# A change to a kernel

A Trainium2 kernel in raw Bass. Each change is traced through the code before it is run; then its result is given, and at the end why.

## The inputs

From the reference program:

~~~python
D_MODEL = 1024
BATCH = 1
SEQ = 2048
DEPTH = 1
N_MIXERS = 4
BLOCK = 128
EPS = 1e-6
SB_HEADS = 16
SB_HEAD_DIM = D_MODEL // SB_HEADS
SB_WIDTH = SB_HEADS * SB_HEAD_DIM
GM_WIDTH = 2 * D_MODEL
GM_CHUNK = 128
GM_GROUPS = 16
CV_WIDTH = 2 * D_MODEL
CV_KERNEL = 31
FX_HEADS = 16
FX_HEAD_DIM = D_MODEL // FX_HEADS
FX_WIDTH = FX_HEADS * FX_HEAD_DIM
kernel_name = "hybrid_sb_gmlp_conv_fox_trunk"
_drawn_inputs = setup_inputs
def setup_inputs(seed: int = 0) -> dict:
    key = jax.random.key(seed)
    ks = iter(jax.random.split(key, 32))
    nA, nB, nC, nD = _layer_counts()
    f32 = jnp.float32
    def nrm(shape, scale):
        return jax.random.normal(next(ks), shape, f32) * scale
    def gain(n, width):
        return 1.0 + nrm((n, width), 0.02)
    d_in = D_MODEL ** -0.5
    return {
        "x": nrm((BATCH, SEQ, D_MODEL), 1.0),
        "a_norm": gain(nA, D_MODEL),
        "a_w_in": nrm((nA, D_MODEL, 4 * SB_WIDTH), d_in),
        "a_w_out": nrm((nA, SB_WIDTH, D_MODEL), SB_WIDTH ** -0.5),
        "b_norm": gain(nB, D_MODEL),
        "b_w_in": nrm((nB, D_MODEL, 3 * GM_WIDTH), d_in),
        "b_v_ln_g": gain(nB, GM_WIDTH),
        "b_v_ln_b": nrm((nB, GM_WIDTH), 0.02),
        "b_w_s": nrm((nB, GM_GROUPS, GM_CHUNK, GM_CHUNK), GM_CHUNK ** -0.5),
        "b_b_s": 1.0 + nrm((nB, GM_GROUPS, GM_CHUNK), 0.1),
        "b_w_out": nrm((nB, GM_WIDTH, D_MODEL), GM_WIDTH ** -0.5),
        "c_norm": gain(nC, D_MODEL),
        "c_w_in": nrm((nC, D_MODEL, 3 * CV_WIDTH), d_in),
        "c_conv_w": nrm((nC, CV_KERNEL, CV_WIDTH), CV_KERNEL ** -0.5),
        "c_conv_b": nrm((nC, CV_WIDTH), 0.02),
        "c_ln_g": gain(nC, CV_WIDTH),
        "c_ln_b": nrm((nC, CV_WIDTH), 0.02),
        "c_w_out": nrm((nC, CV_WIDTH, D_MODEL), CV_WIDTH ** -0.5),
        "d_norm": gain(nD, D_MODEL),
        "d_w_in": nrm((nD, D_MODEL, 4 * FX_WIDTH + FX_HEADS), d_in),
        "d_b_f": 3.0 + nrm((nD, FX_HEADS), 0.5),
        "d_w_out": nrm((nD, FX_WIDTH, D_MODEL), FX_WIDTH ** -0.5),
        "final_norm": 1.0 + nrm((D_MODEL,), 0.02),
    }
def setup_inputs(seed=0):
    import zlib
    import numpy as np
    out = dict(_drawn_inputs(seed))
    spreads = {}
    factors = {'a_norm': 4.658, 'final_norm': 2.825}
    for name, (base, spread) in spreads.items():
        noise = np.random.default_rng([zlib.crc32(name.encode()), seed]).standard_normal(out[name].shape)
        drawn = base * np.exp(spread * noise) if base else spread * noise
        out[name] = __import__('jax').numpy.asarray(drawn.astype(out[name].dtype))
    for name, factor in factors.items():
        out[name] = (out[name] * factor).astype(out[name].dtype)
    return out
~~~

## The kernel

This version passes the check below. Parts that the changes do not touch are left out, as marked.

~~~python
import concourse.bass as bass
from concourse import mybir
from contextlib import ExitStack
F32 = mybir.dt.float32
F32R = mybir.dt.float32r
BF16 = mybir.dt.bfloat16
ALU = mybir.AluOpType
ACT = mybir.ActivationFunctionType
P = 128
S = 2048
D = 1024
H = 16
DH = D // H
KT = D // P
NB = S // P
CH = 512
NC = S // CH
CB = CH // P
EPS = 1e-6
Z_SCALE = DH ** -0.5
HD = D // 2
HH = H // 2
GB = 2
GT = GB * P
SCRATCH = 1024
KB = 1024
AT_IDENT = SCRATCH + 128
AT_HT_HI = AT_IDENT + 512
AT_HT_LO = AT_HT_HI + 64 * KB
BASE = AT_HT_LO + 64 * KB
AT_W = [(BASE + 8 * KB * b, BASE + 8 * KB * b + 4 * KB) for b in range(2)]
AT_Y = BASE + 16 * KB
AT_X = BASE + 24 * KB
AT_U = BASE + 32 * KB
AT_RT = BASE + 56 * KB
AT_DV = BASE + 68 * KB
AT_OST = BASE + 80 * KB
AT_A = BASE + 84 * KB
AT_B = BASE + 86 * KB
AT_MASK = BASE + 88 * KB
AT_VT = BASE + 90 * KB
AT_SMALL = AT_VT + 512
AT_WV = [(BASE, BASE + 16 * KB), (BASE + 32 * KB, BASE + 48 * KB)]
AT_XT = [BASE + 64 * KB, BASE + 68 * KB, BASE + 72 * KB]
AT_XROW = [BASE + 76 * KB, BASE + 84 * KB]
AT_VST = AT_OST
AT_JUNK = BASE + 92 * KB
AT_VFIRST = AT_U + 16 * KB
AT_PAIR = BASE + 76 * KB
AT_WSTAGE = [(BASE + a * KB, BASE + b * KB) for a, b in ((16, 24), (20, 28), (84, 76))]
RW = len(AT_WSTAGE)
AT_WO_HI = AT_HT_HI
AT_WO_LO = AT_HT_LO
AT_SLOT = [(AT_HT_HI + 32 * KB, AT_HT_HI + 40 * KB, AT_HT_LO + 32 * KB),
           (AT_HT_HI + 48 * KB, AT_HT_HI + 56 * KB, AT_HT_LO + 48 * KB)]
AT_SLOT += [(BASE + at * KB, BASE + (at + 8) * KB, BASE + (at + 16) * KB) for at in (0, 24, 48)]
AT_XAGAIN = [AT_HT_LO + 40 * KB, AT_HT_LO + 44 * KB, BASE + 72 * KB, BASE + 76 * KB]
AT_NORM_ROW = AT_HT_LO + 56 * KB
AT_JUNK2 = AT_HT_LO + 60 * KB
AT_STAT2 = AT_HT_LO + 62 * KB
def place(nc, name, shape, dt, offset):
    return nc.alloc_sbuf_tensor_at(name, shape, dt, offset=offset)
def as_f32(ap):
    return ap.bitcast(F32)
QPM = 3 * KT
LAST_G = KT - 2
def column_tiles():
    tiles = []
    for i in range(KT):
        tiles += [("k", i), ("q", i)]
        if i >= 2:
            tiles.append(("g", i - 2))
    return tiles + [("g", i) for i in range(LAST_G, KT)]
def projection_groups():
    number = {tile: n for n, tile in enumerate(TILES)}
    order = []
    for i in range(KT):
        k, q = number["k", i], number["q", i]
        order += [(k, 0), (q, 0), (k, 1)] if i == 0 else [(k, 0), (k, 1), (q, 0)]
        order += [(k, 2), (k, 3), (q, 1), (q, 2), (q, 3)]
        if i >= 2:
            order += [(number["g", i - 2], c) for c in range(NC)]
    first, last = number["g", LAST_G], number["g", KT - 1]
    return order + [(first, 2), (first, 0), (last, 2), (last, 0), (first, 1), (last, 1), (first, 3), (last, 3)]
TILES = column_tiles()
GROUPS = projection_groups()
NT = len(TILES)
NG = len(GROUPS)
GROUP_OF = {(TILES[t][0], TILES[t][1], c): g for g, (t, c) in enumerate(GROUPS)}
FIRST_G = [min(g for g, (t, _) in enumerate(GROUPS) if t == n) for n in range(NT)]
FINAL_G = [max(g for g, (t, _) in enumerate(GROUPS) if t == n) for n in range(NT)]
def stores_through(g):
    return sum(16 if TILES[t][0] == "g" else 32 for t, _ in GROUPS[:g + 1])
GATES_STORED = stores_through(NG - 1)
def column_tile_index(tile):
    kind, pair = tile
    return {"q": 0, "k": KT, "g": 2 * KT}[kind] + pair
STEPS = [(h, c, j, r) for h in range(H) for c in range(NC) for j in range(c, NC) for r in range(CB)]
HS = len(STEPS) // H
NS = len(STEPS)
LEAD_SCORES = 9
LEAD_TURN = 2
LEAD_SCAN = 6
RU, RZ, RT, RO, RP = 3, 2, 3, 2, 2
TURN_AFTER = 4
BEFORE = 5
LEAD_FILL = 6
FILL_NUM, FILL_DEN = 6688, 2000
def filled(n):
    made = BEFORE * QPM + LEAD_FILL * min(n + 1 + LEAD_SCORES, LEAD_SCORES)
    return min(made + max(n + 1, 0) * FILL_NUM // FILL_DEN, NG * QPM)
def done_step(g):
    n = -LEAD_SCORES - 1
    while filled(n) < (g + 1) * QPM:
        n += 1
    return n
DONE = [done_step(g) for g in range(NG)]
LOAD_W = {DONE[FINAL_G[t - 2]] + 1: t for t in range(2, NT)}
HI_W = {n + 5: t for n, t in LOAD_W.items()}
LO_W = {n + 7: t for n, t in LOAD_W.items()}
GROUPS_DONE = {n: [g for g in range(BEFORE, NG) if DONE[g] == n] for n in range(-LEAD_SCORES, NS + 8)}
LOW_LAG = 3
MADE_LOW = {n: [g for g in range(BEFORE, NG) if DONE[g] + (LOW_LAG if BEFORE + 3 <= g < NG - 2 else 2) == n]
            for n in range(-LEAD_SCORES, NS + 12)}
WO_FROM = [DONE[GROUP_OF["g", KT - 1, c]] + 1 for c in range(2)]
WO_AT = {WO_FROM[k // (KT // 2)] + k % (KT // 2): k for k in range(KT)}
WO_HIGH_AT = {n + 6: k for n, k in WO_AT.items()}
def each_head(offsets):
    return {max(HS * h + at, -LEAD_SCORES): (h, j) for h in range(H) for j, at in enumerate(offsets) if h or j > 1}
PAIR_LOAD = each_head((-17, -14, -10, -3))
PAIR_DIF = each_head((-14, -11, -7, 0))
PAIR_HI = each_head((-12, -9, -5, 2))
PAIR_LO = each_head((-10, -7, -3, 4))
TG = S // GT
OUTM = GB * 2 * QPM
RG = len(AT_SLOT)
RX = len(AT_XAGAIN)
SHORT_FROM = DONE[GROUP_OF["g", KT - 1, 2]] + 1
LAST_K_FROM = NS - HS + 4 * CB + 3
REST_FROM = DONE[NG - 1] + 1
PIECE = 2
PIECES = KT // PIECE
PIECE_STEP = [SHORT_FROM + 8, SHORT_FROM + 11, SHORT_FROM + 14, LAST_K_FROM + 4] + [REST_FROM + at for at in (6, 7, 8, 10)]
LAST_PIECE_STEP = PIECE_STEP[-1] + 4
SUM_AT = {n: i for i, n in enumerate(PIECE_STEP)}
GATE_AT = {n + 2: i for i, n in enumerate(PIECE_STEP)}
LOW_AT = {n + 4: i for i, n in enumerate(PIECE_STEP)}
OUT_FROM = REST_FROM
OUT_FILL = 6
def out_filled(n):
    return min(max(n + 1 - OUT_FROM, 0) * OUT_FILL, OUTM)
def score_cols(m):
    _, c, j, r = STEPS[m]
    return r * P if j == c else 0
def sigma_block(m):
    _, c, j, r = STEPS[m]
    return CB - 1 - r if j == c else r
def turn_width(m):
    _, c, j, _ = STEPS[m]
    return (sigma_block(m) + 1) * P if j == c else CH
def chunk_end(m):
    h, c, j, r = STEPS[m]
    return NC * h + c if j == NC - 1 and r == CB - 1 else None
def inside(m):
    return 0 <= m < NS
CHAIN = 5
def rms_chain(nc, dve, chain, count, mean_sq, root, recip, tmp):
    def link(ins):
        nonlocal count
        ins.then_inc(chain, 1)
        count = count + 1
        dve.wait_ge(chain, count)
    link(nc.vector.reciprocal(recip, root))
    link(nc.vector.tensor_tensor(tmp, recip, recip, ALU.mult))
    link(nc.vector.tensor_tensor(tmp, tmp, mean_sq, ALU.mult))
    link(nc.vector.tensor_scalar(tmp, tmp, -0.5, 1.5, ALU.mult, ALU.add))
    link(nc.vector.tensor_tensor(recip, recip, tmp, ALU.mult))
    return count
def all_stages(nc, x, xT, a_norm, w_v, w_qkg, w_out, wo_low_parts, v_dram, qk_hi, qk_lo, g_dram, o_hi, o_lo,
                         final_norm, out):
    with ExitStack() as ctx:
        def sem(name):
            return ctx.enter_context(nc.semaphore(name))
        def sems(name, count):
            return [sem(f"{name}{n}") for n in range(count)]
# ... lines 186 to 199 left out
        scale = place(nc, "token_scale", [P, NB], F32, AT_SMALL + 32 + 256)
# ... lines 201 to 218 left out
        wo_hi = place(nc, "wo_hi", [P, KT, D], F32R, AT_WO_HI)
        wo_raw = place(nc, "wo_raw", [P, KT, D], F32, AT_WO_HI)
        wo_lo = place(nc, "wo_lo", [P, KT, D], F32R, AT_WO_LO)
# ... lines 222 to 224 left out
        oa = [place(nc, f"o_part_hi{n}", [P, KT, GT], F32, at[0]) for n, at in enumerate(AT_SLOT)]
        ob = [place(nc, f"o_part_lo{n}", [P, KT, GT], F32, at[1]) for n, at in enumerate(AT_SLOT)]
        gt = [place(nc, f"gate{n}", [P, KT, GT], F32, at[2]) for n, at in enumerate(AT_SLOT)]
        m_hi = [place(nc, f"gated_hi{n}", [P, KT, GT], F32R, at[1]) for n, at in enumerate(AT_SLOT)]
        m_lo = [place(nc, f"gated_lo{n}", [P, KT, GT], F32R, at[2]) for n, at in enumerate(AT_SLOT)]
        xy = [place(nc, f"x_again{n}", [P, D], F32, at) for n, at in enumerate(AT_XAGAIN)]
        norm_row = place(nc, "final_norm_row", [P, D], F32, AT_NORM_ROW)
        junk2 = place(nc, "square_junk2", [P, D], BF16, AT_JUNK2)
        stat2 = place(nc, "stat2", [P, RX, 4], F32, AT_STAT2)
        last_sum = place(nc, "last_block_sum", [P, 1], F32, AT_STAT2 + 128)
        def pb(name):
            return ctx.enter_context(nc.psum_tensor(name, [P, CH], F32))
        z_ps = [pb(f"z_ps{n}") for n in range(RZ)]
        t_ps = [pb(f"turn_ps{n}") for n in range(RT)]
        o_ps = pb("o_ps")
        p_ps = [pb(f"proj_ps{n}") for n in range(RP)]
        row_ps = z_ps + t_ps[:2]
        v_ps = p_ps + [t_ps[2], o_ps]
        y_ps = [p_ps, z_ps, t_ps[:2], [t_ps[2], o_ps]]
# ... lines 244 to 312 left out
        s_mlo = sem("gated_lo_ready")
        s_xy = sems("x_again_loaded", RX)
        s_nrow = sem("final_norm_loaded")
        s_y = sem("y_half_ready")
        s_res = sem("residual_half_added")
        s_ysq = sem("y_sum_squares")
        s_ymean = sem("y_mean_square")
        s_yroot = sem("y_root")
        s_ychain = sem("y_rms_chain")
        s_ylast = sem("last_sum_squares_added")
        s_out = sem("out_ready")
        s_stored = sems("out_stored", RX)
        s_laststored = sem("last_columns_stored")
        def block_of(s):
            return s // CB, slice((s % CB) * P, (s % CB + 1) * P)
        def piece_ks(i):
            k = i % PIECES * PIECE
            return slice(k, k + PIECE)
        def y_banks(n):
            return y_ps[max(n - 1, 0) % len(y_ps)]
        def quarter(q):
            return slice(2 * q, 2 * q + 2)
        def loads_of_xT(n):
            return n // 3 + (1 if n % 3 == 2 else 0)
        def v_stored(eng, v):
            eng.wait_ge(s_vout[v % 2], sum(32 if n % NB else 16 for n in range(v % 2, v + 1, 2)))
        def dv_free(eng, h, j):
            if h and j < NC - 1:
                eng.wait_ge(s_dvused, (NC - 1) * (h - 1) + j + 1)
            if h and j == NC - 1:
                eng.wait_ge(s_o, NC * h)
        with nc.Block() as block:
            @block.sync
            def _(sp):
                def load_x(s):
                    if s >= 2:
                        sp.wait_ge(s_sumsq, s - 1)
                    sp.dma_start(xrow[s % 2][:], x[s * P:(s + 1) * P, :]).then_inc(s_x[s % 2], 16)
                def load_xT(n):
                    if n >= 3:
                        sp.wait_ge(s_hlo, n - 2)
                    sp.dma_start(xt[n % 3][:], xT[n % NB]).then_inc(s_xT[n % 3], 16)
                def load_first(b, q):
                    sp.dma_start(xt[b][:, quarter(q), :], xT[b][:, quarter(q), :]).then_inc(s_xTq[b][q], 16)
                def load_wv_first(k):
                    sp.dma_start(wv_raw[0][:, k, :], w_v[0, :, k, :]).then_inc(s_wvraw[0][k], 16)
                def load_wv_second(q):
                    sp.dma_start(wv_raw[1][:, quarter(q), :], w_v[1, :, quarter(q), :]).then_inc(s_wvraw[1][q], 16)
                def load_pair(h, j):
                    d = NC * h + j
                    if d >= 2:
                        sp.wait_ge(s_dlo, d - 1)
                    blocks = slice(j * CB, (j + 1) * CB)
                    sp.dma_start(va[d % 2][:], v_dram[h, 0:P, blocks, :]).then_inc(s_va[d % 2], 16)
                    sp.dma_start(vb[d % 2][:], v_dram[h, 1:P + 1, blocks, :]).then_inc(s_va[d % 2], 16)
                def load_w(t):
                    if t >= 2:
                        sp.wait_ge(s_p, FINAL_G[t - 2] + 1)
                    sp.dma_start(w_raw[t % 2][:], w_qkg[column_tile_index(TILES[t])]).then_inc(s_wraw[t % 2], 16)
                def load_out_weight(k):
                    if k == 0:
                        sp.wait_ge(s_sumsq, NB)
                    if k >= RW:
                        sp.wait_ge(s_wost[k % RW], 16 * (k // RW))
                    sp.dma_start(stage_raw[k % RW][:], w_out[k * P:(k + 1) * P, :]).then_inc(s_woraw[k % RW], 16)
                def store_out_weight(k):
                    rows = slice(k * P, (k + 1) * P)
                    sp.wait_ge(s_wolo, k + 1)
                    sp.dma_start(wo_low_parts[rows, :], as_f32(stage_lo[k % RW][:])).then_inc(s_wost[k % RW], 16)
                def out_weights_stored(k):
                    for n in range(RW):
                        sp.wait_ge(s_wost[n], 16 * len(range(n, k + 1, RW)))
                def load_k(h, j):
                    sp.wait_ge(s_gst, stores_through(GROUP_OF["k", h // 2, j]))
                    if h:
                        sp.wait_ge(s_z, STEPS.index((h - 1, j, j, CB - 1)) + 1)
                    rows, cols = slice(D + h * DH, D + (h + 1) * DH), slice(j * CH, (j + 1) * CH)
                    sp.dma_start(as_f32(k_parts[0:DH, cols]), qk_hi[rows, cols]).then_inc(s_k[j], 16)
                    sp.dma_start(as_f32(k_parts[DH:P, cols]), qk_lo[rows, cols]).then_inc(s_k[j], 16)
                def load_q(h, c):
                    sp.wait_ge(s_gst, stores_through(GROUP_OF["q", h // 2, c]))
                    before = (h, c - 2) if c >= 2 else (h - 1, c + 2)
                    if before[0] >= 0:
                        sp.wait_ge(s_z, STEPS.index((*before, NC - 1, CB - 1)) + 1)
                    rows, cols = slice(h * DH, (h + 1) * DH), slice(c * CH, (c + 1) * CH)
                    for tile, top, bottom in ((q_parts, qk_hi, qk_lo), (q_swapped, qk_lo, qk_hi)):
                        sp.dma_start(as_f32(tile[c % 2][0:DH, :]), top[rows, cols]).then_inc(s_q[c % 2], 16)
                        sp.dma_start(as_f32(tile[c % 2][DH:P, :]), bottom[rows, cols]).then_inc(s_q[c % 2], 16)
                def chunk_stored(c):
                    sp.wait_ge(s_oout[c % RO], 32 * ((NC * (H - 1) + c) // RO + 1))
                def load_group(t, k, loaded):
                    rows, cols = slice(k.start * P, k.stop * P), slice(t * GT, (t + 1) * GT)
                    for tile, src in ((oa, o_hi), (ob, o_lo), (gt, g_dram)):
                        sp.dma_start(tile[t % RG][:, k, :], src[rows, cols].rearrange("(k p) t -> p k t", p=P)).then_inc(loaded, 16)
                def load_xy(b):
                    if b >= RX:
                        sp.wait_ge(s_stored[b % RX], 16 * (b // RX))
                    sp.dma_start(xy[b % RX][:], x[b * P:(b + 1) * P, :]).then_inc(s_xy[b % RX], 16)
# ... lines 411 to 457 left out
                for n in range(-LEAD_SCORES, NS):
# ... lines 459 to 483 left out
                    if n in WO_AT:
# ... lines 485 to 488 left out
                        sp.dma_start(wo_raw[:, k, :], w_out[rows, :]).then_inc(s_woagain[k], 16)
                        sp.dma_start(as_f32(wo_lo[:, k, :]), wo_low_parts[rows, :]).then_inc(s_wolow, 16)
                    if n == SHORT_FROM:
                        sp.wait_ge(s_p, GROUP_OF["g", KT - 1, 2] + 1)
# ... lines 493 to 503 left out
                    if n == REST_FROM:
                        sp.wait_ge(s_p, NG)
                        load_group(1, slice(0, KT), s_in[1])
                        sp.dma_start(norm_row[:], final_norm.rearrange("(a n) -> a n", a=1).to_broadcast([P, D])).then_inc(s_nrow, 16)
                    if n == NS - 2:
                        sp.wait_ge(s_z, NS)
                        sp.wait_ge(s_gst, GATES_STORED)
                        chunk_stored(1)
                        load_group(2, slice(0, KT), s_in[2])
                    if n == NS - 1:
                        sp.wait_ge(s_t, NS)
                        load_group(3, slice(0, KT), s_in[3])
                sp.wait_ge(s_o, H * NC)
# ... lines 517 to 519 left out
                load_group(4, slice(0, KT), s_in[4])
                for t in range(RG, TG):
                    chunk_stored(t // GB)
                    sp.wait_ge(s_y, 2 * GB * (t - RG + 1))
                    load_group(t, slice(0, KT), s_in[t % RG])
                    for b in range(GB):
                        load_xy(GB * (t - RG) + RX + b)
                for b in range(GB * (TG - RG) + RX, NB):
                    load_xy(b)
                for b in range(NB - RX, NB):
                    sp.wait_ge(s_stored[b % RX], 16 * (b // RX + 1))
                sp.wait_ge(s_laststored, 16)
            @block.gpsimd
            def _(pool):
                nc.gpsimd.memset(ident[:], 0.0).then_inc(s_ident, 1)
                pool.wait_ge(s_ident, 1)
                nc.gpsimd.affine_select(out=ident[:], in_=ident[:], compare_op=ALU.not_equal, fill=1.0, base=0,
                                        pattern=[[-1, P]], channel_multiplier=1).then_inc(s_ident, 1)
                nc.gpsimd.memset(unbroken[:], 1.0).then_inc(s_const, 1)
                pool.wait_ge(s_const, 1)
                nc.gpsimd.affine_select(out=unbroken[:], in_=unbroken[:], compare_op=ALU.is_ge, fill=0.0, base=0,
                                        pattern=[[-1, CH]], channel_multiplier=1).then_inc(s_const, 1)
                pool.wait_ge(s_norm, 16)
                for t in range(NT):
                    pool.wait_ge(s_wraw[t % 2], 16 * (t // 2 + 1))
                    for k in range(KT):
                        last = nc.gpsimd.tensor_scalar(w_raw[t % 2][:, k, :], w_raw[t % 2][:, k, :], norm_col[:, k:k + 1], None, ALU.mult)
                    last.then_inc(s_wnormed, 1)
            @block.tensor
            def _(pe):
                def turn_scale(s):
                    c, tok = block_of(s)
                    pe.wait_ge(s_chain, CHAIN * (s + 1))
                    nc.tensor.transpose(row_ps[c][:, tok], scale[:, s:s + 1].to_broadcast([P, P]), ident[:]).then_inc(s_row, 1)
                def products(v, ks):
                    f, (c, tok) = v // NB, block_of(v % NB)
                    for k in ks:
                        for n, (a, b) in enumerate(((hT_hi, wv_hi[f]), (hT_hi, wv_lo[f]), (hT_lo, wv_hi[f]))):
                            last = nc.tensor.matmul(v_ps[v % len(v_ps)][:], a[:, c, k, tok], b[:, k, :],
                                                    start=(k == 0 and n == 0), stop=(k == KT - 1 and n == 2))
                    return last
                for q in range(KT // 2):
                    for v in range(2):
# ... lines 563 to 570 left out
                        if q == KT // 2 - 1:
                            last.then_inc(s_v, 1)
                pe.wait_ge(s_ident, 2)
                for v in range(2, 2 * NB):
# ... lines 575 to 616 left out
                def turn(m):
                    _, c, j, _ = STEPS[m]
                    r = sigma_block(m)
                    unit = (m // CB) % RU
                    pe.wait_ge(s_r, m - m % CB + CB)
                    for t in range(turn_width(m) // P):
                        lo = t * P if j == c else 0
                        last = nc.tensor.transpose(t_ps[m % RT][:, t * P:(t + 1) * P],
                                                   u_t[unit][t][:, r * P - lo:(r + 1) * P - lo], ident[:])
                    last.then_inc(s_t, 1)
                def weigh(m):
                    h, c, j, r = STEPS[m]
                    w = turn_width(m)
                    if c == 0 and r == 0:
                        pe.wait_ge(s_dlo, NC * h + j + 1)
                    begin, end = j == c and r == 0, j == NC - 1 and r == CB - 1
                    if begin and NC * h + c:
                        pe.wait_ge(s_ost, NC * h + c)
                    pe.wait_ge(s_lo, m + 1)
                    weights = dv_head[:, j * CB + sigma_block(m), :]
                    nc.tensor.matmul(o_ps[:, 0:w], weights, rt_hi[m % RT][:, 0:w], start=begin, stop=False)
                    last = nc.tensor.matmul(o_ps[:, 0:w], weights, rt_lo[m % RT][:, 0:w], start=False, stop=end)
                    if end:
                        last.then_inc(s_o, 1)
                    elif j == c and r == CB - 1:
                        last.then_inc(s_dvused, 1)
                def put_out(start, stop):
                    for i in range(start, stop):
                        t, half, m = i // OUTM, i // QPM, i % QPM
                        n, f, k = half // 2, half % 2, m // 3
                        if i == 0:
                            pe.wait_ge(s_woparts, KT)
                            pe.wait_ge(s_wolow, 16 * KT)
                            pe.wait_ge(s_plo, NG - 1)
                        if i == QPM:
                            pe.wait_ge(s_plo, NG)
                        if half == 0 and m % (3 * PIECE) == 0:
                            pe.wait_ge(s_plow, k // PIECE + 1)
                        if i == OUTM:
                            pe.wait_ge(s_plow, 2 * PIECES)
                        if t >= 2 and i % OUTM == 0:
                            pe.wait_ge(s_mlo, t - 1)
                        if m == 0 and n == 1:
                            pe.wait_ge(s_res, f + 1)
                        if m == 0 and n >= len(y_ps) + 1:
                            pe.wait_ge(s_res, 2 * (n - len(y_ps)) + f + 1)
                        a, b = ((m_hi, wo_hi), (m_hi, wo_lo), (m_lo, wo_hi))[m % 3]
                        tok = slice(n % GB * P, (n % GB + 1) * P)
                        last = nc.tensor.matmul(y_banks(n)[f][:], a[t % RG][:, k, tok], b[:, k, f * CH:(f + 1) * CH],
                                                start=(m == 0), stop=(m == QPM - 1))
                        if m == QPM - 1:
                            last.then_inc(s_y, 1)
                project(0, filled(-LEAD_SCORES - 1))
                pe.wait_ge(s_vfirst, 16)
                for k in range(KT):
                    last = nc.tensor.transpose(t_ps[2][:, k * NB:(k + 1) * NB], v_first[:, k * P:(k + 1) * P], ident[0:NB, 0:NB])
                last.then_inc(s_vturned, 1)
                for n in range(-LEAD_SCORES, NS):
                    if inside(n + LEAD_SCORES):
                        scores(n + LEAD_SCORES)
                    if inside(n + LEAD_TURN):
                        if n + LEAD_TURN == RT - 1:
                            pe.wait_ge(s_vT, 1)
                        turn(n + LEAD_TURN)
                    project(filled(n - 1), filled(n))
                    put_out(out_filled(n - 1), out_filled(n))
                    if inside(n):
                        weigh(n)
                pe.wait_ge(s_u, NS)
                pe.wait_ge(s_ost, H * NC)
                put_out(out_filled(NS - 1), TG * OUTM)
            @block.scalar
            def _(act):
                def square(s):
                    act.wait_ge(s_x[s % 2], 16 * (s // 2 + 1))
                    if s:
                        act.wait_ge(s_sumsq, s)
                    nc.scalar.activation(junk[:], xrow[s % 2][:], ACT.Square, accum_out=stat[:, s, 0:1]).then_inc(s_sumsq, 1)
                def root(s):
                    act.wait_ge(s_mean, s + 1)
                    nc.scalar.activation(stat[:, s, 2:3], stat[:, s, 1:2], ACT.Sqrt).then_inc(s_root, 1)
                def h_hi(n):
                    c, tok = block_of(n % NB)
                    if n < NB:
                        act.wait_ge(s_xT[n % 3], 16 * loads_of_xT(n))
                    else:
                        act.wait_ge(s_scaled, n - NB + 1)
                        act.wait_ge(s_v, n + 1)
                    nc.scalar.activation(hT_hi[:, c, :, tok], xt[n % 3][:], ACT.Copy).then_inc(s_hhi, 1)
                def first_hi(b, q):
                    c, tok = block_of(b)
                    act.wait_ge(s_xTq[b][q], 16)
                    nc.scalar.activation(hT_hi[:, c, quarter(q), tok], xt[b][:, quarter(q), :],
                                         ACT.Copy).then_inc(s_hhi if q == KT // 2 - 1 else s_qhi, 1)
                def wv_high(f, k):
                    act.wait_ge(s_wvraw[f][k if f == 0 else k // 2], 16)
                    nc.scalar.activation(wv_hi[f][:, k, :], wv_raw[f][:, k, :], ACT.Copy, scale=norm_col[:, k:k + 1]).then_inc(s_wvhi, 1)
                def empty_v(v):
                    f, t = v // NB, v % NB
# ... lines 716 to 718 left out
                    act.wait_ge(s_chain, CHAIN * (t + 1))
                    nc.scalar.activation(vst[v % 2][:], v_ps[v % len(v_ps)][:], ACT.Copy, scale=scale[:, t:t + 1]).then_inc(s_vst, 1)
                    act.wait_ge(s_vst, v + 1)
                    heads = slice(f * HH, (f + 1) * HH)
# ... lines 723 to 726 left out
                def dv_hi(h, j):
                    d = NC * h + j
                    act.wait_ge(s_dif, d + 1)
                    dv_free(act, h, j)
                    nc.scalar.activation(dv_head[:, j * CB:(j + 1) * CB, 0:DH], va[d % 2][:], ACT.Copy).then_inc(s_dhi, 1)
                def weight_hi(t):
                    act.wait_ge(s_wnormed, t + 1)
                    nc.scalar.activation(w_hi[t % 2][:], w_raw[t % 2][:], ACT.Copy).then_inc(s_whi, 1)
                def made_high(g):
                    kind = TILES[GROUPS[g][0]][0]
                    act.wait_ge(s_p, g + 1)
                    if g:
                        act.wait_ge(s_gst, stores_through(g - 1))
                    if kind == "g":
                        nc.scalar.activation(as_f32(made_hi[:]), p_ps[g % RP][:], ACT.Sigmoid).then_inc(s_phi, 1)
                    else:
                        nc.scalar.activation(made_hi[:], p_ps[g % RP][:], ACT.Copy).then_inc(s_phi, 1)
# ... lines 744 to 754 left out
                def out_weight_hi(k):
                    act.wait_ge(s_woraw[k % RW], 16 * (k // RW + 1))
                    nc.scalar.activation(stage_hi[k % RW][:], stage_raw[k % RW][:], ACT.Copy).then_inc(s_wohi, 1)
                def out_weight_high(k):
                    act.wait_ge(s_woagain[k], 16)
                    nc.scalar.activation(wo_hi[:, k, :], wo_raw[:, k, :], ACT.Copy).then_inc(s_woparts, 1)
                def stick(m):
                    w = CH - score_cols(m)
                    act.wait_ge(s_z, m + 1)
                    nc.scalar.activation(u_t[(m // CB) % RU][STEPS[m][3]][:, 0:w], z_ps[m % RZ][:, 0:w],
                                         ACT.Sigmoid, scale=-Z_SCALE).then_inc(s_u, 1)
                def hi(m):
                    w = turn_width(m)
                    act.wait_ge(s_t, m + 1)
                    nc.scalar.activation(rt_hi[m % RT][:, 0:w], t_ps[m % RT][:, 0:w], ACT.Copy).then_inc(s_hi, 1)
                def empty(e):
                    act.wait_ge(s_o, e + 1)
                    if e >= RO:
                        act.wait_ge(s_oout[e % RO], 32 * (e // RO))
                    nc.scalar.activation(o_st[e % RO][:], o_ps[:], ACT.Copy).then_inc(s_ost, 1)
                def store_o(e):
                    h, c = e // NC, e % NC
                    rows, cols = slice(h * DH, (h + 1) * DH), slice(c * CH, (c + 1) * CH)
                    act.wait_ge(s_ost, e + 1)
                    act.dma_start(o_hi[rows, cols], o_st[e % RO][0:DH, :]).then_inc(s_oout[e % RO], 16)
                    act.dma_start(o_lo[rows, cols], o_st[e % RO][DH:P, :]).then_inc(s_oout[e % RO], 16)
                def piece_start(i):
                    t, k = i // PIECES, piece_ks(i)
                    act.wait_ge(s_psum, i + 1)
                    for j in range(k.start, k.stop):
                        for b in range(GB):
                            part = oa[t][:, j, b * P:(b + 1) * P]
                            first = t * GB + b
                            last = nc.scalar.activation(part, part, ACT.Identity, bias=vT[:, j, first:first + 1])
                    last.then_inc(s_pstart, 1)
                def piece_high(i):
                    t, k = i // PIECES, piece_ks(i)
                    act.wait_ge(s_pgated, i + 1)
                    nc.scalar.activation(m_hi[t][:, k, :], oa[t][:, k, :], ACT.Copy).then_inc(s_phigh, 1)
                def gated_high(t):
                    act.wait_ge(s_gated, t - 1)
                    nc.scalar.activation(m_hi[t % RG][:], oa[t % RG][:], ACT.Copy).then_inc(s_mhi, 1)
                def y_root(n):
                    act.wait_ge(s_ymean, n + 1)
                    nc.scalar.activation(stat2[:, n % RX, 2:3], stat2[:, n % RX, 1:2], ACT.Sqrt).then_inc(s_yroot, 1)
                def finish(n):
                    act.wait_ge(s_res, 2 * n + 2)
                    if n:
                        act.wait_ge(s_ysq, n)
                    nc.scalar.activation(junk2[:], xy[n % RX][:], ACT.Square, accum_out=stat2[:, n % RX, 0:1]).then_inc(s_ysq, 1)
                    y_root(n)
                    act.wait_ge(s_out, n + 1)
                    act.dma_start(out[n * P:(n + 1) * P, :], xy[n % RX][:]).then_inc(s_stored[n % RX], 16)
                def finish_last(n):
                    act.wait_ge(s_res, 2 * n + 1)
                    act.wait_ge(s_ysq, n)
                    nc.scalar.activation(junk2[:, 0:CH], xy[n % RX][:, 0:CH], ACT.Square, accum_out=last_sum[:]).then_inc(s_ysq, 1)
                    act.wait_ge(s_res, 2 * n + 2)
                    nc.scalar.activation(junk2[:, CH:D], xy[n % RX][:, CH:D], ACT.Square,
                                         accum_out=stat2[:, n % RX, 0:1]).then_inc(s_ysq, 1)
                    y_root(n)
                    for f in range(2):
                        cols = slice(f * CH, (f + 1) * CH)
                        act.wait_ge(s_out, n + 1 + f)
                        act.dma_start(out[n * P:(n + 1) * P, cols], xy[n % RX][:, cols]).then_inc(
                            s_stored[n % RX] if f == 0 else s_laststored, 16)
                act.wait_ge(s_zero, 1)
                nc.scalar.activation(zeros[:], none[:], ACT.Sqrt).then_inc(s_zero, 1)
                act.wait_ge(s_norm, 16)
                for q in range(KT // 2):
                    for b in range(2):
                        wv_high(0, 2 * q + b)
                        first_hi(b, q)
                h_hi(2)
                square(0)
# ... lines 830 to 883 left out
                    if n in WO_HIGH_AT:
                        out_weight_high(WO_HIGH_AT[n])
                for t in range(1, TG):
                    if t + 1 < TG:
                        gated_high(t + 1)
                    for b in range(GB):
                        finish(GB * (t - 1) + b)
                for n in range(GB * (TG - 1), NB - 1):
                    finish(n)
                finish_last(NB - 1)
            @block.vector
            def _(dve):
                def mean(s):
                    dve.wait_ge(s_sumsq, s + 1)
                    nc.vector.tensor_scalar(stat[:, s, 1:2], stat[:, s, 0:1], 1.0 / D, EPS, ALU.mult, ALU.add).then_inc(s_mean, 1)
                def chain(s):
                    dve.wait_ge(s_root, s + 1)
                    rms_chain(nc, dve, s_chain, CHAIN * s, stat[:, s, 1:2], stat[:, s, 2:3], scale[:, s:s + 1], stat[:, s, 3:4])
                def scaled(s):
                    n = NB + s
                    c, tok = block_of(s)
                    dve.wait_ge(s_xT[n % 3], 16 * loads_of_xT(n))
                    dve.wait_ge(s_row, s + 1)
                    row = row_ps[c][:, tok].unsqueeze(1).to_broadcast([P, KT, P])
                    nc.vector.tensor_tensor(xt[n % 3][:], xt[n % 3][:], row, ALU.mult).then_inc(s_scaled, 1)
                def h_lo(n):
                    c, tok = block_of(n % NB)
                    dve.wait_ge(s_hhi, n + 1)
                    nc.vector.tensor_tensor(hT_lo[:, c, :, tok], xt[n % 3][:], as_f32(hT_hi[:, c, :, tok]),
                                            ALU.subtract).then_inc(s_hlo, 1)
                def first_lo(b, q):
                    c, tok = block_of(b)
                    last = q == KT // 2 - 1
                    dve.wait_ge(s_hhi if last else s_qhi, b + 1 if last else 2 * q + b + 1)
                    nc.vector.tensor_tensor(hT_lo[:, c, quarter(q), tok], xt[b][:, quarter(q), :],
                                            as_f32(hT_hi[:, c, quarter(q), tok]), ALU.subtract).then_inc(s_hlo if last else s_qlo, 1)
                def wv_low(f, k):
                    dve.wait_ge(s_wvhi, KT * f + k + 1)
                    nc.vector.scalar_tensor_tensor(wv_lo[f][:, k, :], wv_raw[f][:, k, :], norm_col[:, k:k + 1],
                                                   as_f32(wv_hi[f][:, k, :]), ALU.mult, ALU.subtract).then_inc(s_wvlo, 1)
                def dif(h, j):
                    d = NC * h + j
                    dve.wait_ge(s_va[d % 2], 32 * (d // 2 + 1))
                    nc.vector.tensor_tensor(va[d % 2][:], vb[d % 2][:], va[d % 2][:], ALU.subtract).then_inc(s_dif, 1)
                def dv_low(h, j):
                    d = NC * h + j
                    dve.wait_ge(s_dhi, d + 1)
                    blocks = slice(j * CB, (j + 1) * CB)
                    nc.vector.tensor_tensor(dv_head[:, blocks, DH:P], va[d % 2][:], as_f32(dv_head[:, blocks, 0:DH]),
                                            ALU.subtract).then_inc(s_dlo, 1)
                def out_weight_lo(k):
                    dve.wait_ge(s_wohi, k + 1)
                    nc.vector.tensor_tensor(stage_lo[k % RW][:], stage_raw[k % RW][:], as_f32(stage_hi[k % RW][:]),
                                            ALU.subtract).then_inc(s_wolo, 1)
                def weight_lo(t):
                    dve.wait_ge(s_whi, t + 1)
                    nc.vector.tensor_tensor(w_lo[t % 2][:], w_raw[t % 2][:], as_f32(w_hi[t % 2][:]), ALU.subtract).then_inc(s_wlo, 1)
                def made_low(g):
                    kind = TILES[GROUPS[g][0]][0]
                    dve.wait_ge(s_phi, g + 1)
                    if kind == "g":
                        nc.vector.tensor_tensor(as_f32(made_lo[:]), p_ps[g % RP][:], as_f32(made_hi[:]), ALU.mult).then_inc(s_plo, 1)
                    else:
                        nc.vector.tensor_tensor(made_lo[:], p_ps[g % RP][:], as_f32(made_hi[:]), ALU.subtract).then_inc(s_plo, 1)
                def scan(m):
# ... lines 949 to 956 left out
                    dve.wait_ge(s_u, m + 1)
                    nc.vector.tensor_tensor_scan(u, u, other, start, ALU.mult, op).then_inc(s_r, 1)
                def lo(m):
                    w = turn_width(m)
                    dve.wait_ge(s_hi, m + 1)
                    nc.vector.tensor_tensor(rt_lo[m % RT][:, 0:w], t_ps[m % RT][:, 0:w],
                                            as_f32(rt_hi[m % RT][:, 0:w]), ALU.subtract).then_inc(s_lo, 1)
                def piece_sum(i):
                    t, k = i // PIECES, piece_ks(i)
                    dve.wait_ge(s_in[t], 48)
                    if i == PIECES - 1:
                        dve.wait_ge(s_first, 48)
                    nc.vector.tensor_tensor(oa[t][:, k, :], oa[t][:, k, :], ob[t][:, k, :], ALU.add).then_inc(s_psum, 1)
                def piece_gate(i):
                    t, k = i // PIECES, piece_ks(i)
                    dve.wait_ge(s_pstart, i + 1)
                    nc.vector.tensor_tensor(oa[t][:, k, :], oa[t][:, k, :], gt[t][:, k, :], ALU.mult).then_inc(s_pgated, 1)
                def piece_low(i):
                    t, k = i // PIECES, piece_ks(i)
                    dve.wait_ge(s_phigh, i + 1)
                    nc.vector.tensor_tensor(m_lo[t][:, k, :], oa[t][:, k, :], as_f32(m_hi[t][:, k, :]), ALU.subtract).then_inc(s_plow, 1)
                def group_start(t):
                    dve.wait_ge(s_in[t % RG], 48 * (t // RG + 1))
                    nc.vector.tensor_tensor(oa[t % RG][:], oa[t % RG][:], ob[t % RG][:], ALU.add).then_inc(s_sum, 1)
                    dve.wait_ge(s_sum, t - 1)
                    blocks = oa[t % RG][:].rearrange("p k (b t) -> p k b t", t=P)
                    start_v = vT[:, :, t * GB:(t + 1) * GB].unsqueeze(3).to_broadcast([P, KT, GB, P])
                    nc.vector.tensor_tensor(blocks, blocks, start_v, ALU.add).then_inc(s_start, 1)
                def gated(t):
                    dve.wait_ge(s_start, t - 1)
                    nc.vector.tensor_tensor(oa[t % RG][:], oa[t % RG][:], gt[t % RG][:], ALU.mult).then_inc(s_gated, 1)
                def gated_low(t):
                    dve.wait_ge(s_mhi, t - 1)
                    nc.vector.tensor_tensor(m_lo[t % RG][:], oa[t % RG][:], as_f32(m_hi[t % RG][:]), ALU.subtract).then_inc(s_mlo, 1)
                def residual(n, f):
                    if f == 0:
                        dve.wait_ge(s_xy[n % RX], 16 * (n // RX + 1))
                    dve.wait_ge(s_y, 2 * n + f + 1)
                    cols = slice(f * CH, (f + 1) * CH)
                    nc.vector.tensor_tensor(xy[n % RX][:, cols], y_banks(n)[f][:], xy[n % RX][:, cols], ALU.add).then_inc(s_res, 1)
                def norm_block(n, parts=1):
                    st = stat2[:, n % RX]
                    dve.wait_ge(s_ysq, n + parts)
                    if parts == 2:
                        nc.vector.tensor_tensor(st[:, 0:1], st[:, 0:1], last_sum[:], ALU.add).then_inc(s_ylast, 1)
                        dve.wait_ge(s_ylast, 1)
                    nc.vector.tensor_scalar(st[:, 1:2], st[:, 0:1], 1.0 / D, EPS, ALU.mult, ALU.add).then_inc(s_ymean, 1)
                    dve.wait_ge(s_yroot, n + 1)
                    rms_chain(nc, dve, s_ychain, CHAIN * n, st[:, 1:2], st[:, 2:3], st[:, 3:4], st[:, 0:1])
                    for f in range(parts):
                        cols = slice(f * D // parts, (f + 1) * D // parts)
                        nc.vector.scalar_tensor_tensor(xy[n % RX][:, cols], xy[n % RX][:, cols], st[:, 3:4], norm_row[:, cols],
                                                       ALU.mult, ALU.mult).then_inc(s_out, 1)
                nc.vector.memset(none[:], 0.0).then_inc(s_zero, 1)
                for q in range(KT // 2):
                    for b in range(2):
                        wv_low(0, 2 * q + b)
                        first_lo(b, q)
                h_lo(2)
                mean(0)
                chain(0)
                for s in range(3, NB + 2):
# ... lines 1019 to 1068 left out
                        group_start(t + 1)
                        gated(t + 1)
                    for n in range(GB * (t - 1), GB * t):
                        if n:
                            residual(n, 0)
                            residual(n, 1)
                        norm_block(n)
                        if n % GB == 0 and t + 1 < TG:
                            gated_low(t + 1)
                for n in range(GB * (TG - 1), NB):
                    residual(n, 0)
                    residual(n, 1)
                    norm_block(n, parts=1 if n < NB - 1 else 2)
def stick_breaking_layer(nc, x, xT, a_norm, w_v, w_qkg, w_out, final_norm, out):
    def scratch(name, shape, dt):
        return nc.dram_tensor(name, shape, dt, kind="Internal").ap()
    v_dram = scratch("v_rows", [H, P + 1, NB, DH], F32)
    qk_hi = scratch("qk_hi_cols", [2 * D, S], F32)
    qk_lo = scratch("qk_lo_cols", [2 * D, S], F32)
    g_dram = scratch("gate_cols", [D, S], F32)
    o_hi = scratch("o_hi_cols", [D, S], F32)
    o_lo = scratch("o_lo_cols", [D, S], F32)
    wo_low_parts = scratch("w_out_lo_rows", [D, D], F32)
    all_stages(nc, x, xT, a_norm, w_v, w_qkg, w_out, wo_low_parts, v_dram, qk_hi, qk_lo, g_dram, o_hi, o_lo, final_norm, out)
def kernel(**inputs):
# ... lines 1094 to 1110 left out
    args = [nc.dram_tensor(name, a.shape, mybir.dt.from_np(a.dtype), kind="ExternalInput").ap() for name, a in arrays.items()]
    out = nc.dram_tensor("out", (S, D), F32, kind="ExternalOutput").ap()
# ... lines 1113 to 1116 left out
~~~

## The check

Each version is built for the chip and then run in the instruction-level simulator with its race detector on. The run must end, and the outputs must be finite and agree with the reference within bounds. A version can fail by a data race, a semaphore race, a deadlock, NaN or inf, wrong values, a read of memory that it has not written, or a refusal by the build. The simulator fills memory that was never written with NaN and refuses most reads of bytes that still belong to an earlier tile.

## Change 1, to the kernel above

~~~diff
--- before.py
+++ after.py
@@ -231,7 +231,7 @@
         norm_row = place(nc, "final_norm_row", [P, D], F32, AT_NORM_ROW)
         junk2 = place(nc, "square_junk2", [P, D], BF16, AT_JUNK2)
         stat2 = place(nc, "stat2", [P, RX, 4], F32, AT_STAT2)
-        last_sum = place(nc, "last_block_sum", [P, 1], F32, AT_STAT2 + 128)
+        last_sums = place(nc, "last_block_sums", [P, 4], F32, AT_STAT2 + 128)
         def pb(name):
             return ctx.enter_context(nc.psum_tensor(name, [P, CH], F32))
         z_ps = [pb(f"z_ps{n}") for n in range(RZ)]
@@ -319,10 +319,14 @@
         s_ymean = sem("y_mean_square")
         s_yroot = sem("y_root")
         s_ychain = sem("y_rms_chain")
-        s_ylast = sem("last_sum_squares_added")
+        s_ylast = sem("last_first_squares_added")
+        s_yfactor = sem("last_factor")
+        s_scaledy = sem("last_columns_times_norm")
         s_out = sem("out_ready")
         s_stored = sems("out_stored", RX)
         s_laststored = sem("last_columns_stored")
+        LAST = NB - 1
+        LAST_PARTS = [slice(0, CH), slice(CH, CH + CH // 2), slice(CH + CH // 2, D)]
         def block_of(s):
             return s // CB, slice((s % CB) * P, (s % CB + 1) * P)
         def piece_ks(i):
@@ -526,6 +530,8 @@
                         load_xy(GB * (t - RG) + RX + b)
                 for b in range(GB * (TG - RG) + RX, NB):
                     load_xy(b)
+                sp.wait_ge(s_out, LAST + 2)
+                sp.dma_start(out[LAST * P:(LAST + 1) * P, CH:D], xy[(LAST + 1) % RX][:, CH:D]).then_inc(s_laststored, 16)
                 for b in range(NB - RX, NB):
                     sp.wait_ge(s_stored[b % RX], 16 * (b // RX + 1))
                 sp.wait_ge(s_laststored, 16)
@@ -684,7 +690,15 @@
                         weigh(n)
                 pe.wait_ge(s_u, NS)
                 pe.wait_ge(s_ost, H * NC)
-                put_out(out_filled(NS - 1), TG * OUTM)
+                put_out(out_filled(NS - 1), TG * OUTM - QPM)
+                pe.wait_ge(s_res, 2 * (LAST - len(y_ps)) + 2)
+                for cols in LAST_PARTS[1:]:
+                    for k in range(KT):
+                        for n, (a, b) in enumerate(((m_hi, wo_hi), (m_hi, wo_lo), (m_lo, wo_hi))):
+                            last = nc.tensor.matmul(y_banks(LAST)[1][:, cols.start - CH:cols.stop - CH],
+                                                    a[(TG - 1) % RG][:, k, (GB - 1) * P:GB * P], b[:, k, cols],
+                                                    start=(k == 0 and n == 0), stop=(k == KT - 1 and n == 2))
+                    last.then_inc(s_y, 1)
             @block.scalar
             def _(act):
                 def square(s):
@@ -805,19 +819,15 @@
                     y_root(n)
                     act.wait_ge(s_out, n + 1)
                     act.dma_start(out[n * P:(n + 1) * P, :], xy[n % RX][:]).then_inc(s_stored[n % RX], 16)
-                def finish_last(n):
-                    act.wait_ge(s_res, 2 * n + 1)
-                    act.wait_ge(s_ysq, n)
-                    nc.scalar.activation(junk2[:, 0:CH], xy[n % RX][:, 0:CH], ACT.Square, accum_out=last_sum[:]).then_inc(s_ysq, 1)
-                    act.wait_ge(s_res, 2 * n + 2)
-                    nc.scalar.activation(junk2[:, CH:D], xy[n % RX][:, CH:D], ACT.Square,
-                                         accum_out=stat2[:, n % RX, 0:1]).then_inc(s_ysq, 1)
-                    y_root(n)
-                    for f in range(2):
-                        cols = slice(f * CH, (f + 1) * CH)
-                        act.wait_ge(s_out, n + 1 + f)
-                        act.dma_start(out[n * P:(n + 1) * P, cols], xy[n % RX][:, cols]).then_inc(
-                            s_stored[n % RX] if f == 0 else s_laststored, 16)
+                def finish_last():
+                    for f, cols in enumerate(LAST_PARTS):
+                        act.wait_ge(s_res, 2 * LAST + f + 1)
+                        act.wait_ge(s_ysq, LAST + f)
+                        nc.scalar.activation(junk2[:, cols], xy[LAST % RX][:, cols], ACT.Square, scale=D ** -0.5,
+                                             accum_out=last_sums[:, f:f + 1]).then_inc(s_ysq, 1)
+                    y_root(LAST)
+                    act.wait_ge(s_out, LAST + 1)
+                    act.dma_start(out[LAST * P:(LAST + 1) * P, 0:CH], xy[(LAST + 1) % RX][:, 0:CH]).then_inc(s_stored[LAST % RX], 16)
                 act.wait_ge(s_zero, 1)
                 nc.scalar.activation(zeros[:], none[:], ACT.Sqrt).then_inc(s_zero, 1)
                 act.wait_ge(s_norm, 16)
@@ -890,7 +900,7 @@
                         finish(GB * (t - 1) + b)
                 for n in range(GB * (TG - 1), NB - 1):
                     finish(n)
-                finish_last(NB - 1)
+                finish_last()
             @block.vector
             def _(dve):
                 def mean(s):
@@ -994,19 +1004,43 @@
                     dve.wait_ge(s_y, 2 * n + f + 1)
                     cols = slice(f * CH, (f + 1) * CH)
                     nc.vector.tensor_tensor(xy[n % RX][:, cols], y_banks(n)[f][:], xy[n % RX][:, cols], ALU.add).then_inc(s_res, 1)
-                def norm_block(n, parts=1):
+                def norm_block(n):
                     st = stat2[:, n % RX]
-                    dve.wait_ge(s_ysq, n + parts)
-                    if parts == 2:
-                        nc.vector.tensor_tensor(st[:, 0:1], st[:, 0:1], last_sum[:], ALU.add).then_inc(s_ylast, 1)
-                        dve.wait_ge(s_ylast, 1)
+                    dve.wait_ge(s_ysq, n + 1)
                     nc.vector.tensor_scalar(st[:, 1:2], st[:, 0:1], 1.0 / D, EPS, ALU.mult, ALU.add).then_inc(s_ymean, 1)
                     dve.wait_ge(s_yroot, n + 1)
                     rms_chain(nc, dve, s_ychain, CHAIN * n, st[:, 1:2], st[:, 2:3], st[:, 3:4], st[:, 0:1])
-                    for f in range(parts):
-                        cols = slice(f * D // parts, (f + 1) * D // parts)
-                        nc.vector.scalar_tensor_tensor(xy[n % RX][:, cols], xy[n % RX][:, cols], st[:, 3:4], norm_row[:, cols],
-                                                       ALU.mult, ALU.mult).then_inc(s_out, 1)
+                    nc.vector.scalar_tensor_tensor(xy[n % RX][:], xy[n % RX][:], st[:, 3:4], norm_row[:], ALU.mult, ALU.mult).then_inc(s_out, 1)
+                def last_block():
+                    here, scaled_y = xy[LAST % RX], xy[(LAST + 1) % RX]
+                    st = stat2[:, LAST % RX]
+                    dve.wait_ge(s_stored[(LAST + 1) % RX], 16 * ((LAST - RX + 1) // RX + 1))
+                    for f, cols in enumerate(LAST_PARTS):
+                        bank = y_banks(LAST)[min(f, 1)]
+                        at = cols.start - min(f, 1) * CH
+                        dve.wait_ge(s_y, 2 * LAST + f + 1)
+                        nc.vector.tensor_tensor(here[:, cols], bank[:, at:at + cols.stop - cols.start], here[:, cols], ALU.add).then_inc(s_res, 1)
+                        dve.wait_ge(s_res, 2 * LAST + f + 1)
+                        nc.vector.tensor_tensor(scaled_y[:, cols], here[:, cols], norm_row[:, cols], ALU.mult).then_inc(s_scaledy, 1)
+                        if f == 1:
+                            dve.wait_ge(s_ysq, LAST + 2)
+                            nc.vector.tensor_tensor(last_sums[:, 3:4], last_sums[:, 0:1], last_sums[:, 1:2], ALU.add).then_inc(s_ylast, 1)
+                            dve.wait_ge(s_ylast, 1)
+                            nc.vector.tensor_scalar(last_sums[:, 3:4], last_sums[:, 3:4], 1.0, EPS, ALU.mult, ALU.add).then_inc(s_ylast, 1)
+                    dve.wait_ge(s_ylast, 2)
+                    dve.wait_ge(s_ysq, LAST + 3)
+                    nc.vector.tensor_tensor(st[:, 1:2], last_sums[:, 2:3], last_sums[:, 3:4], ALU.add).then_inc(s_ymean, 1)
+                    dve.wait_ge(s_yroot, LAST + 1)
+                    nc.vector.reciprocal(st[:, 3:4], st[:, 2:3]).then_inc(s_yfactor, 1)
+                    dve.wait_ge(s_yfactor, 1)
+                    nc.vector.scalar_tensor_tensor(st[:, 0:1], st[:, 3:4], st[:, 3:4], st[:, 1:2], ALU.mult, ALU.mult).then_inc(s_yfactor, 1)
+                    dve.wait_ge(s_yfactor, 2)
+                    nc.vector.tensor_scalar(st[:, 0:1], st[:, 0:1], -0.5, 1.5, ALU.mult, ALU.add).then_inc(s_yfactor, 1)
+                    dve.wait_ge(s_yfactor, 3)
+                    dve.wait_ge(s_scaledy, len(LAST_PARTS))
+                    for f in range(2):
+                        cols = slice(f * CH, (f + 1) * CH)
+                        nc.vector.tensor_scalar(scaled_y[:, cols], scaled_y[:, cols], st[:, 3:4], st[:, 0:1], ALU.mult, ALU.mult).then_inc(s_out, 1)
                 nc.vector.memset(none[:], 0.0).then_inc(s_zero, 1)
                 for q in range(KT // 2):
                     for b in range(2):
@@ -1075,10 +1109,11 @@
                         norm_block(n)
                         if n % GB == 0 and t + 1 < TG:
                             gated_low(t + 1)
-                for n in range(GB * (TG - 1), NB):
+                for n in range(GB * (TG - 1), LAST):
                     residual(n, 0)
                     residual(n, 1)
-                    norm_block(n, parts=1 if n < NB - 1 else 2)
+                    norm_block(n)
+                last_block()
 def stick_breaking_layer(nc, x, xT, a_norm, w_v, w_qkg, w_out, final_norm, out):
     def scratch(name, shape, dt):
         return nc.dram_tensor(name, shape, dt, kind="Internal").ap()
~~~

### Trace

1. The hunks in order.
- `last_sum` [P,1] becomes `last_sums` [P,4] at AT_STAT2 + 128.
- Semaphores `s_yfactor` and `s_scaledy` are new; `LAST` = 15; `LAST_PARTS` = 0:512, 512:768, 768:1024.
- Sync queue: waits `s_out` 17, then stores columns 512:1024 from `xy[0]`.
- Tensor engine: `put_out` stops QPM = 24 matmuls early; a new loop writes bank `y_banks(15)[1]` in two column parts, each raising `s_y`.
- Scalar engine: `finish_last` squares three parts into `last_sums` and stores columns 0:512 from `xy[0]`.
- Vector engine: `norm_block` loses `parts`; `last_block` replaces the two `residual` calls and the `norm_block` call for block 15.

2. Space. `stat2` is 4·4·4 = 64 bytes at AT_STAT2, and `last_sums` is bytes 128 to 143. AT_STAT2 is AT_HT_LO + 62 KB, inside the 64 KB region. `junk2` ends at 60 + 2 = 62 KB. Nothing overlaps.

3. Does the split matmul loop address what `put_out` addressed? Half 31 has t = 7, n = 15, f = 1. There t % RG = 7 % 5 = 2 and tok = 128:256; the new loop has `(TG - 1) % RG` = 2 and `(GB - 1) * P:GB * P`, which is the same. The dropped wait was `s_res` ≥ 2·(15−4)+2 = 24, and the new line waits for 24. The group waits at i % OUTM == 0 have already run for t = 7. Bank: y_ps[14 % 4] = t_ps[:2], last used by block 11 (10 % 4 = 2), whose residuals bring `s_res` to 24. Operands and reuse agree.

4. Does the second part's `start` damage the first part? By the Trainium skill's PSUM page, the first matmul's flag clears only the written-bits over the bank and not the data. The first part has finished accumulating, so its 256 columns survive.

5. Can the Vector engine read that bank while the Tensor engine writes it? Counts: `s_y` is 31 after half 30, 32 after the 512:768 part, 33 after the last part. `last_block` at f = 1 passes `dve.wait_ge(s_y, 32)` and reads `bank[:, 0:256]` of t_ps[1]. Right after the increment the Tensor engine starts 24 matmuls into columns 256:512 of t_ps[1]. No wait stands between the two parts; the only new `s_res` wait precedes both. The PSUM page of the Trainium skill says that a Tensor write and a Vector read of one bank and quadrant collide even at disjoint columns. So the bank is accessed by two engines with nothing ordering them. This stays open as a bank conflict.

6. `xy[0]` as the scaled output. Its last tenant is block 12. `dve.wait_ge(s_stored[0], 16 * (12 // 4 + 1))` is 64, which is the stores of blocks 0, 4, 8 and 12. Those are issued by `finish`, whose store for block 12 waits last for `s_out` 13 from an earlier `norm_block`. No load follows block 12 in slot 0, since blocks 13, 14 and 15 use slots 1, 2 and 3. The reuse is safe.

7. `here` is `xy[3]`. Who fills it? `load_xy(15)` waits `s_stored[3]` ≥ 16·3 = 48, then starts `sp.dma_start(xy[3][:], x[1920:2048, :]).then_inc(s_xy[3], 16)`. In the version before, `residual(15, 0)` began with `dve.wait_ge(s_xy[n % RX], 16 * (n // RX + 1))`, that is `s_xy[3]` ≥ 64. What does `last_block` wait on before `tensor_tensor(here[:, cols], bank[...], here[:, cols], ALU.add)` at f = 0? Only `s_stored[0]` ≥ 64 and `s_y` ≥ 31. The `s_xy[3]` wait is gone.

8. Does another path order that load before the add? `s_y` 31 comes from matmuls of m_hi, m_lo and the output weights, none of which reads `xy`. `s_stored[0]` comes from block 12's output store. The preceding Vector wait is `residual(14, 0)` on `s_xy[2]` ≥ 64, for block 14's load. Block 15's load is a later DMA on the Sync queue, and the Trainium skill says that DMA completion is not ordered by the issuing engine; only the full semaphore count shows that data has landed. The last `s_xy[3]` wait on the Vector engine is for block 11, at 48. The Scalar engine reads `xy[3]` only after `s_res` 31, which comes from the add itself. Nothing orders the load's write with the Vector read and write of `xy[3]`. This is a data race.

9. Could the timing hide it? The load of 512 KB is issued once block 11's store has landed, and blocks 12 to 14 are then finished, so the data may arrive in time and the values may come out right. A detector that looks for an ordering between the accesses still finds none.

10. Remaining semaphores. `s_res`: 30 after block 14, then 31, 32, 33; `finish_last` waits 31, 32, 33, as does the Vector engine itself. `s_ysq`: 15, then 16, 17, 18; the Vector waits are 17 at f = 1 and 18 after the loop. At f = 1 the Scalar engine needs `s_res` 32, raised before that Vector wait, so no cycle forms. `s_ymean` reaches 16 for `y_root(15)`, `s_yroot` 16, `s_yfactor` 1, 2, 3, `s_scaledy` 3, `s_out` 16 and 17. The final Sync waits are `s_stored` ≥ 64 in each of the four slots, met by the Scalar stores, and `s_laststored` ≥ 16. All counts are met.

11. Arithmetic. Square with scale D^-0.5 sums to squares over D; column 3 becomes parts 0 + 1 + EPS, and part 2 is added for the mean. The step is reciprocal·(1.5 − 0.5·r²·mean), applied by two [P,1] fp32 scalars to y·norm. This is the old Newton step, and dependent Vector operations have waits between them. `norm_row` was waited for before the earlier blocks or in omitted lines; the earlier `norm_block` calls read it on the same engine. Operands are legal.

12. Weighing. Two faults remain: the unwaited load of `xy[3]`, reached at f = 0 and unordered on every schedule, and the collision in t_ps[1] at f = 1. Both are unordered accesses to one memory. No deadlock, space or arithmetic fault was found. The forecast is a data race, met first at block 15's first add into `xy[3]`.

Verdict before the run: it fails with a data race (chance of passing: 4 in 100).

### Result

The version failed with a data race.

~~~text
RaceCondition: Single-core race (core 0)
READ(x_again3_152) without proper synchronization with prior op WRITE(x_again3_152) that updates x_again_loaded3 to 64, but this READ only waited on x_again_loaded3 >= 48. The prior op is SDMA packets on HWDGE queue of SP (qSPDynamicHW) engines 0,1,2,3,4,5,6,7,8,9,10,11,12,13,14,15 (#680 on engine 0).
Prior Instruction I-1273 :  SP DMACopy wait:S[out_stored3]>=48 out=[dt.float32@x_again3_152_set:[[1024, 128], [1, 1024]]] in=[dt.float32@in_x_set+1966080:[[1024, 128], [1, 1024]]] queue=qSPDynamicHW mode=Copy oob_is_err=True cce_op=AluOpType.bypass single_packet=False ant_dge_precooked=True  update:S[x_again_loaded3]+=16
Current Instruction I-21134 : DVE TensorTensor wait:S[y_half_ready]>=31 out=[dt.float32@x_again3_152_set:[[1024, 128], [1, 512]]] in=[dt.float32@turn_ps0_set:[[512, 128], [1, 512]], dt.float32@x_again3_152_set:[[1024, 128], [1, 512]]] op=AluOpType.add  update:S[residual_half_added]++1
~~~

## Trying a fix

Step 7 found this fault. The message's read is `last_block`'s add at f = 0 (`y_half_ready` 31); the write is `load_xy(15)`, raising `x_again_loaded3` to 64, while block 11's 48 is the last count waited for. Restoring the wait before the loop covers all three adds.

~~~diff
--- before.py
+++ after.py
@@ -1016,4 +1016,5 @@
                     st = stat2[:, LAST % RX]
                     dve.wait_ge(s_stored[(LAST + 1) % RX], 16 * ((LAST - RX + 1) // RX + 1))
+                    dve.wait_ge(s_xy[LAST % RX], 16 * (LAST // RX + 1))
                     for f, cols in enumerate(LAST_PARTS):
                         bank = y_banks(LAST)[min(f, 1)]
~~~

The wait for `s_xy[3]` at 64 orders the whole load before every access to `here`. `load_xy(15)` needs only block 11's store and precedes the Sync wait for `s_out` 17, so no deadlock forms. The open risk is step 5: `t_ps[1]` is read in columns 0:256 while matmuls write 256:512. The bytes are disjoint, so a detector that compares bytes would let it pass; one that compares banks would not. Chance of passing: 82 in 100.

The patched version failed with a data race.

~~~text
PsumBankConflict: PSUM bank conflict (core 0): DVE READ(turn_ps1) and the earlier PE WRITE(turn_ps1) both use PSUM bank 3, partitions 0-31, and nothing orders them: the earlier instruction is PE instruction #8619 and engine DVE is only synchronized with PE instructions through #8600. Two engines may not access one 2048-byte PSUM bank within the same 32-partition quadrant at the same time, reads included and whether or not their bytes overlap (here partitions 0-127 on PE and 0-127 on DVE): the bank is one single-ported RAM per partition and the hardware does not arbitrate. On trn2 the NEFF runs to completion and NRT reports TRAINIUM_NC_ERROR_TYPE_PSUM_COLLISION (NRT_EXEC_COMPLETED_WITH_ERR, code 1004), a colliding read can return corrupted data and a colliding Activation or DVE write is mostly dropped; measured for every pairing of a PE write, an Activation read or write and a DVE read or write in one block, clean across quadrants and across banks. Order the two with a semaphore wait, or put them on different banks. (neuron-cc's scheduler fences such pairs, in a pass concourse does no
~~~

### A second try, on top of the first

The first fault is gone: the run now passes the add into `xy[3]` and shows the conflict of step 5, which that fault hid. After `s_y` 32 the Vector engine reads columns 0:256 of `t_ps[1]`, while the Tensor engine starts 24 matmuls into columns 256:512 of that bank. The split over `LAST_PARTS[1:]` with one bank set it off. A wait for `s_res` 32 between the parts would order them but make the last 24 matmuls wait for the add. A second bank keeps the overlap that the split is for. `y_banks(LAST + 1)[0]` is `t_ps[2]`, used last by block 12's first half, whose read raises `s_res` to 25. The first part still needs 24, and the second needs 25.

~~~diff
--- before.py
+++ after.py
@@ -692,9 +692,10 @@
                 pe.wait_ge(s_ost, H * NC)
                 put_out(out_filled(NS - 1), TG * OUTM - QPM)
-                pe.wait_ge(s_res, 2 * (LAST - len(y_ps)) + 2)
-                for cols in LAST_PARTS[1:]:
+                for f, cols in enumerate(LAST_PARTS[1:]):
+                    pe.wait_ge(s_res, 2 * (LAST - len(y_ps)) + 2 + f)
+                    bank = (y_banks(LAST)[1], y_banks(LAST + 1)[0])[f]
                     for k in range(KT):
                         for n, (a, b) in enumerate(((m_hi, wo_hi), (m_hi, wo_lo), (m_lo, wo_hi))):
-                            last = nc.tensor.matmul(y_banks(LAST)[1][:, cols.start - CH:cols.stop - CH],
+                            last = nc.tensor.matmul(bank[:, cols.start - CH:cols.stop - CH],
                                                     a[(TG - 1) % RG][:, k, (GB - 1) * P:GB * P], b[:, k, cols],
                                                     start=(k == 0 and n == 0), stop=(k == KT - 1 and n == 2))
@@ -1018,5 +1019,5 @@
                     dve.wait_ge(s_xy[LAST % RX], 16 * (LAST // RX + 1))
                     for f, cols in enumerate(LAST_PARTS):
-                        bank = y_banks(LAST)[min(f, 1)]
+                        bank = (*y_banks(LAST), y_banks(LAST + 1)[0])[f]
                         at = cols.start - min(f, 1) * CH
                         dve.wait_ge(s_y, 2 * LAST + f + 1)
~~~

The three parts of block 15 now use `t_ps[0]`, `t_ps[1]` and `t_ps[2]`, so no add reads a bank that is being written. Both engines keep columns 256:512 for the last part. The wait for 25 rests on block 12's add, which needs only `s_y` 25, so no cycle forms. The counts of `s_y` and `s_res` do not change. A third hidden fault in the new scaling lines is the remaining risk, and it looks small. Chance of passing: 92 in 100.

The patched version passed the check.

The run confirms that both faults are gone and the counts meet; the patched version was not run on a chip. The first patch cures the race, and the second cures the bank conflict and keeps the split and its overlap, at the price of a third bank. The wait for 25 is the one that the reuse of `t_ps[2]` needs. The forecast's "needs only `s_y` 25" is false: `residual(12, 0)` also waits for `s_xy[0]` at 64, which rests on block 8's store, so still no cycle forms.

## Why change 1 failed

Two rules decide the case. The first is that only the full completion count shows that a transfer has landed. Before the change, `residual(15, 0)` held it with `dve.wait_ge(s_xy[n % RX], 16 * (n // RX + 1))`. On a chip a late load would let the add read block 11's leftovers, or would overwrite the sum. The load is issued well ahead, so timing would likely hide it on many runs (not run).

The second is that two engines may not access one PSUM bank in one quadrant at once, disjoint columns included. Before the change one `s_y` increment followed the whole half, so the add had no later write to that bank beside it.

The trace in hindsight. The forecast was right. Steps 7 and 8 decided the first failure, and step 5 the second, which the first had hidden. Step 11 relied on left-out lines for the `s_nrow` wait.

Step 12 called both faults a data race; the second run reported the one in `t_ps[1]` as a PSUM bank conflict. The patched version has neither.

To carry over. When a change replaces a helper call with an inlined special case for the last block, list every wait inside the helper, the load-completion wait above all, and find each one in the new code with its count. When it also splits a matmul group to overlap its read, give each part its own bank, with the wait that the reuse of that bank needs; without a second bank, where the parts share a quadrant, a semaphore wait has to order the read and the next part's writes.
